# A change to a kernel

A Trainium2 kernel in Tile. Each change is traced through the code before it is run; then its result is given, and at the end why.

## The inputs

From the reference program:

~~~python
D_MODEL = 1024
BATCH = 1
SEQ = 2048
DEPTH = 1
EXPAND = 2
D_MIX = EXPAND * D_MODEL
GROUP_W = D_MIX // 2
RET_HEADS = 8
RET_HEAD_DIM = GROUP_W // RET_HEADS
CHUNK = 128
ROPE_THETA = 10000.0
POOL_WINDOWS = (2, 4, 8, 16)
N_POOL = len(POOL_WINDOWS)
POOL_C = GROUP_W // N_POOL
N_PROJ = 6
EPS = 1e-6
kernel_name = "hybrid_retention_pool_parallel_heads"
_drawn_inputs = setup_inputs
def setup_inputs(seed: int = 0) -> dict:
    key = jax.random.key(seed)
    ks = jax.random.split(key, 10)
    x = jax.random.normal(ks[0], (BATCH, SEQ, D_MODEL), jnp.float32)
    offs = jax.random.randint(ks[1], (BATCH, 1), 0, 1024, dtype=jnp.int32)
    positions = (offs + jnp.arange(SEQ, dtype=jnp.int32)[None, :]).astype(jnp.int32)
    w_in = jax.random.normal(ks[2], (DEPTH, D_MODEL, N_PROJ * GROUP_W), jnp.float32) * D_MODEL ** -0.5
    w_out = jax.random.normal(ks[3], (DEPTH, D_MIX, D_MODEL), jnp.float32) * D_MIX ** -0.5
    pool_w = jax.random.normal(ks[4], (DEPTH, N_POOL, POOL_C, POOL_C), jnp.float32) * POOL_C ** -0.5
    pool_scale = 1.0 + 0.1 * jax.random.normal(ks[5], (DEPTH, GROUP_W), jnp.float32)
    ret_norm_g = 1.0 + 0.02 * jax.random.normal(ks[6], (DEPTH, GROUP_W), jnp.float32)
    pre_norm_g = 1.0 + 0.02 * jax.random.normal(ks[7], (DEPTH, D_MODEL), jnp.float32)
    post_norm_g = 1.0 + 0.02 * jax.random.normal(ks[8], (DEPTH, D_MODEL), jnp.float32)
    return {"x": x, "positions": positions, "w_in": w_in, "w_out": w_out,
            "pool_w": pool_w, "pool_scale": pool_scale, "ret_norm_g": ret_norm_g,
            "pre_norm_g": pre_norm_g, "post_norm_g": post_norm_g}
def setup_inputs(seed=0):
    import zlib
    import numpy as np
    out = dict(_drawn_inputs(seed))
    spreads = {}
    factors = {}
    for name, (base, spread) in spreads.items():
        noise = np.random.default_rng([zlib.crc32(name.encode()), seed]).standard_normal(out[name].shape)
        drawn = base * np.exp(spread * noise) if base else spread * noise
        out[name] = __import__('jax').numpy.asarray(drawn.astype(out[name].dtype))
    for name, factor in factors.items():
        out[name] = (out[name] * factor).astype(out[name].dtype)
    return out
~~~

## The kernel

This version passes the check below.

~~~python
import math
from contextlib import ExitStack
import numpy as np
import concourse.bass as bass
import concourse.tile as tile
from concourse import mybir
from concourse._compat import with_exitstack
F32 = mybir.dt.float32
F32R = mybir.dt.float32r
I32 = mybir.dt.int32
AF = mybir.ActivationFunctionType
ALU = mybir.AluOpType
P = 128
SEQ = 2048
DM = 1024
KT = DM // P
KH = KT // 2
BLK = 512
NBLK = SEQ // BLK
CPB = BLK // P
HEADS = 8
HD = 128
FT = 16
EPS = 1e-6
NX, NXH, NT = 13, 6, 16
WINDOWS = (2, 4, 8, 16)
HIST = 16
MAGIC = 12582912.0
RSQRT_SEED = 1597463007.0
PI_SAFE = 3.1415925
GAMMAS = [1.0 - 2.0 ** (-5.0 - h) for h in range(HEADS)]
C_ID, C_TRI, C_G2, C_EPS, C_CNT, C_INVF, C_SGN, C_HPI = 0, 128, 256, 264, 272, 336, 337, 338
C_W = 339
def _two_pi_parts():
    rest = 2.0 * math.pi
    parts = []
    for _ in range(3):
        m, e = math.frexp(rest)
        part = math.ldexp(math.floor(m * 256.0), e - 8)
        parts.append(part)
        rest -= part
    parts.append(float(np.float32(rest)))
    return parts
def _constants():
    c = np.zeros((P, C_W), np.float64)
    idx = np.arange(P, dtype=np.float64)
    c[:, C_ID:C_ID + P] = np.eye(P)
    c[:, C_TRI:C_TRI + P] = idx[:, None] <= idx[None, :]
    for h, g in enumerate(GAMMAS):
        c[:, C_G2 + h] = g ** (P - 1.0 - idx) * HD ** -0.5
        c[:, C_EPS + h] = EPS * g ** (-2.0 * (idx + 1.0))
    for i, w in enumerate(WINDOWS):
        c[:, C_CNT + i * HIST:C_CNT + (i + 1) * HIST] = 1.0 / np.minimum(np.arange(HIST) + 1.0, w)
    half = HD // 2
    expo = -(np.arange(half, dtype=np.float32) / np.float32(half))
    c[:, C_INVF] = np.tile(10000.0 ** expo.astype(np.float64), 2)
    c[:, C_SGN] = np.where(idx < half, -1.0, 1.0)
    c[:, C_HPI] = math.pi / 2.0
    return c.astype(np.float32)
PRODUCTS = {1: ("a", True), 6: ("b", True), 2: ("a", False), 5: ("c", True), 7: ("b", False),
            4: ("b", False), 3: ("c", False)}
@with_exitstack
def layer_kernel(ctx: ExitStack, tc: tile.TileContext, x, xt, pos, wt, wut, wo, pw, cols, postg, const, out):
    nc = tc.nc
    kp = ctx.enter_context(tc.tile_pool(name="kp", bufs=1))
    res = ctx.enter_context(tc.tile_pool(name="res", bufs=1))
    wp = ctx.enter_context(tc.tile_pool(name="wp", bufs=1))
    tmp = ctx.enter_context(tc.tile_pool(name="tmp", bufs=1))
    sml = ctx.enter_context(tc.tile_pool(name="sml", bufs=3))
    ps = ctx.enter_context(tc.tile_pool(name="ps", bufs=1, space=bass.MemoryType.PSUM))
    dr = ctx.enter_context(tc.tile_pool(name="dr", bufs=1, space=bass.MemoryType.DRAM))
    warm = kp.tile([P, 1], F32, name="warm")
    nc.vector.memset(warm, 0.0)
    nc.scalar.activation(out=warm, in_=warm, func=AF.Silu)
    cst = kp.tile([P, C_W], F32, name="cst")
    col = kp.tile([P, 3 * KT], F32, name="col")
    ones = kp.tile([P, P], F32, name="ones")
    ident = cst[:, C_ID:C_ID + P]
    tri4 = cst[:, C_TRI:C_TRI + P].unsqueeze(1).broadcast_to([P, CPB, P])
    wf = [dr.tile([P, DM], F32, name=f"wf{f}", tag=f"wf{f}") for f in range(KT)]
    yd = [dr.tile([P, FT, BLK], F32, name=f"yd{b}", tag=f"yd{b}") for b in range(NBLK)]
    part = [dr.tile([P, DM], F32, name=f"part{s}", tag=f"part{s}") for s in range(SEQ // P)]
    state = [kp.tile([P, HD], F32, name=f"state{h}", tag=f"state{h}") for h in range(HEADS)]
    hist = [kp.tile([P, HIST], F32, name=f"hist{f}", tag=f"hist{f}") for f in range(KT)]
    def X(name):
        return wp.tile([P, BLK], F32, name=name, tag="x", bufs=NX)
    def XH(name):
        return wp.tile([P, BLK], F32, name=name, tag="xh", bufs=NXH)
    def T(name):
        return tmp.tile([P, BLK + HIST], F32, name=name, tag="t", bufs=NT)
    def acc(name):
        return ps.tile([P, BLK], F32, name=name, tag="acc", bufs=4)
    def rps(name):
        return ps.tile([P, BLK], F32, name=name, tag="rt", bufs=4)
    def r32(ap):
        return ap.bitcast(F32R)
    def rsqrt(v, n, name):
        y = sml.tile([P, n], F32, name=f"y_{name}", tag=f"rsy{n}")
        t = sml.tile([P, n], F32, name=f"t_{name}", tag=f"rst{n}")
        nc.vector.tensor_scalar(out=y.bitcast(I32), in0=v.bitcast(I32), scalar1=-0.5, scalar2=RSQRT_SEED,
                                op0=ALU.mult, op1=ALU.add)
        for _ in range(3):
            nc.vector.scalar_tensor_tensor(out=t, in0=y, scalar=-0.5, in1=v, op0=ALU.mult, op1=ALU.mult)
            nc.vector.tensor_tensor(out=t, in0=t, in1=y, op=ALU.mult)
            nc.vector.scalar_tensor_tensor(out=y, in0=t, scalar=1.5, in1=y, op0=ALU.add, op1=ALU.mult)
        return y
    def split(hi, lo, val, eng=None):
        nc.scalar.copy(out=r32(hi), in_=val)
        (eng or nc.vector).tensor_tensor(out=r32(lo), in0=val, in1=hi, op=ALU.subtract)
    slots = []
    def slot():
        if slots:
            for stage in slots.pop(0):
                stage()
    def later(i, stage):
        while len(slots) <= i:
            slots.append([])
        slots[i].append(stage)
    class Resident:
        def __init__(self, n):
            self.n, self.raw, self.hi, self.lo = n, {}, {}, {}
        def tile(self, name):
            return res.tile([P, DM], F32, name=f"{name}_{self.n}", tag="rl", bufs=15)
        def pair(self, name):
            return [self.tile(f"{name}_{q}") for q in range(2)]
        def at(self, p, j):
            s = slice((j % 2) * BLK, (j % 2 + 1) * BLK)
            return r32(self.hi[p][j // 2][:, s]), r32(self.lo[p][j // 2][:, s])
        def combine(self, b11, b12, b21, b22):
            def op(eng, name, a, b, alu):
                t = self.pair(name)
                for q in range(2):
                    if b is b12 or a is b12:
                        for j in range(2):
                            s = slice(j * BLK, (j + 1) * BLK)
                            aa = a[2 * q + j] if a is b12 else a[q][:, s]
                            bb = b[2 * q + j] if b is b12 else b[q][:, s]
                            eng.tensor_tensor(out=t[q][:, s], in0=aa, in1=bb, op=alu)
                    else:
                        eng.tensor_tensor(out=t[q], in0=a[q], in1=b[q], op=alu)
                return t
            t1 = op(nc.gpsimd, "t1", b11, b12, ALU.subtract)
            t2 = op(nc.vector, "t2", b22, t1, ALU.add)
            self.split(1, b11)
            t4 = op(nc.vector, "t4", b21, t2, ALU.subtract)
            self.split(6, t2)
            t3 = op(nc.gpsimd, "t3", b12, b22, ALU.subtract)
            self.split(2, b21)
            self.split(5, t1)
            self.split(7, t3)
            self.split(4, t4, nc.gpsimd)
            self.split(3, b22)
        def split(self, p, val, eng=None):
            self.hi[p], self.lo[p] = [], []
            for q in range(2):
                hi = res.tile([P, DM], F32, name=f"rh{p}{q}_{self.n}", tag="rh", bufs=14)
                lo = self.tile(f"rl{p}{q}")
                split(hi, lo, val[q], eng)
                self.hi[p].append(hi)
                self.lo[p].append(lo)
    def load_h(r, b0, b1):
        b11 = r.pair("b11")
        b12 = [X(f"b12_{r.n}_{j}") for j in range(KH)]
        for q in range(2):
            nc.sync.dma_start(out=b11[q], in_=xt[b0, q])
            for j in range(2):
                nc.sync.dma_start(out=b12[2 * q + j], in_=xt[b1, q][:, j * BLK:(j + 1) * BLK])
        b22, b21 = r.pair("b22"), r.pair("b21")
        for q in range(2):
            nc.sync.dma_start(out=b22[q], in_=xt[b1, 2 + q])
        for q in range(2):
            nc.sync.dma_start(out=b21[q], in_=xt[b0, 2 + q])
        return b11, b12, b21, b22
    def resident_h(r, loaded, b0, b1):
        b11, b12, b21, b22 = loaded
        def scale(ap, k, b):
            nc.vector.scalar_tensor_tensor(out=ap, in0=ap, scalar=col[:, k:k + 1], in1=rb[b],
                                           op0=ALU.mult, op1=ALU.mult)
        half = [slice(j * BLK, (j + 1) * BLK) for j in range(2)]
        for j in range(KH):
            scale(b11[j // 2][:, half[j % 2]], j, b0)
            scale(b12[j], j, b1)
        for t, b in ((b22, b1), (b21, b0)):
            for j in range(KH):
                scale(t[j // 2][:, half[j % 2]], KH + j, b)
        r.combine(b11, b12, b21, b22)
    def resident_o(n, f0):
        r = Resident(n)
        def load(name, f, c0):
            t = r.pair(name)
            for q in range(2):
                nc.sync.dma_start(out=t[q].rearrange("p (f c) -> p f c", f=2),
                                  in_=wo[f + 2 * q:f + 2 * q + 2, :, c0:c0 + BLK].rearrange("f p c -> p f c"))
            return t
        b11 = load("b11", f0, 0)
        b12 = [X(f"b12_{n}_{j}") for j in range(KH)]
        for j in range(KH):
            nc.sync.dma_start(out=b12[j], in_=wo[f0 + j, :, BLK:2 * BLK])
        b22 = load("b22", f0 + KH, BLK)
        b21 = load("b21", f0 + KH, 0)
        r.combine(b11, b12, b21, b22)
        return r
    class Unit:
        def __init__(self, name, quads, uses):
            self.name, self.quads, self.uses = name, quads, uses
            self.op, self.bank = {}, {}
        def load(self):
            self.raw = {}
            for q in ("21", "22", "11", "12"):
                t = X(f"a{q}_{self.name}")
                view = self.quads[q]
                dst = t if len(view.shape) == 2 else t.rearrange("p (f t) -> p f t", f=KH)
                nc.sync.dma_start(out=dst, in_=view)
                self.raw[q] = t
        def add(self, k, a, b, eng):
            t = X(f"s{k}_{self.name}")
            eng.tensor_tensor(out=t, in0=a, in1=b, op=ALU.add)
            self.raw[k] = t
        def split(self, p, k, eng=None):
            hi, lo = XH(f"h{p}_{self.name}"), X(f"l{p}_{self.name}")
            split(hi, lo, self.raw.pop(k), eng)
            self.op[p] = (hi, lo)
        def prep(self, i):
            raw = self.raw
            if i == 0:
                self.add("S1", raw["21"], raw["22"], nc.gpsimd)
                self.add("S3", raw["11"], raw["21"], nc.gpsimd)
            elif i == 1:
                self.add("S2", raw["S1"], raw["11"], nc.vector)
                self.split(1, "11")
            elif i == 2:
                self.add("S4", raw["S2"], raw["12"], nc.gpsimd)
                self.split(6, "S2")
            elif i == 3:
                self.split(2, "12")
            elif i == 4:
                self.split(5, "S1")
            elif i == 5:
                self.split(7, "S3")
            elif i == 7:
                self.split(4, "22", nc.gpsimd)
            elif i == 8:
                self.split(3, "S4")
        def product(self, p, r):
            bank, opens = PRODUCTS[p]
            if opens:
                self.bank[bank] = acc(f"{bank}_{self.name}")
            o = self.bank[bank]
            whi, wlo = self.op.pop(p)
            for j in range(KH):
                ws = slice(j * P, (j + 1) * P)
                wh, wl = r32(whi[:, ws]), r32(wlo[:, ws])
                mh, ml = r.at(p, j)
                more = {"skip_group_check": not opens}
                nc.tensor.matmul(o, wh, mh, start=opens and j == 0, stop=False, **more)
                nc.tensor.matmul(o, wh, ml, start=False, stop=False, **more)
                nc.tensor.matmul(o, wl, mh, start=False, stop=j == KH - 1, **more)
            n = self.name
            if p == 1:
                self.x1 = T(f"x1_{n}")[:, :BLK]
                nc.scalar.copy(out=self.x1, in_=o)
            elif p == 6:
                nc.vector.tensor_tensor(out=o, in0=o, in1=self.x1, op=ALU.subtract)
                self.u2 = T(f"u2_{n}")[:, :BLK]
                nc.scalar.copy(out=self.u2, in_=o)
            elif p == 2:
                self.uses["11"](o, True)
            elif p == 5:
                self.x5 = T(f"x5_{n}")[:, :BLK]
                nc.scalar.copy(out=self.x5, in_=o)
            elif p == 7:
                def c22(dst):
                    nc.vector.tensor_tensor(out=dst, in0=o, in1=self.x5, op=ALU.subtract)
                self.uses["22"](c22, False)
            elif p == 4:
                self.uses["21"](o, True)
            elif p == 3:
                def c12(dst):
                    nc.vector.tensor_tensor(out=dst, in0=o, in1=self.u2, op=ALU.subtract)
                self.uses["12"](c12, False)
    def landed(c, in_psum, name):
        if in_psum:
            t = T(name)[:, :BLK]
            nc.scalar.copy(out=t, in_=c)
            return t
        t = T(name)[:, :BLK]
        c(t)
        return t
    def stats_rows(b, tiles):
        ss = sml.tile([P, 2 * CPB], F32, name=f"ss{b}", tag="ss", bufs=4)
        for st in range(CPB):
            for j in range(2):
                r = tiles(st, j)
                nc.sync.dma_start(out=r, in_=x[b * BLK + st * P:b * BLK + (st + 1) * P, j * BLK:(j + 1) * BLK])
                nc.scalar.activation(out=r, in_=r, func=AF.Square, accum_out=ss[:, 2 * st + j:2 * st + j + 1])
        return ss
    def first_stats(loaded):
        b11, b12, b21, b22 = loaded
        ss = rps("ss")
        n = 0
        for b, tiles in ((0, b11), (1, b12), (1, b22), (0, b21)):
            for j in range(KH):
                src = tiles[j] if tiles is b12 else tiles[j // 2][:, (j % 2) * BLK:(j % 2 + 1) * BLK]
                sq = T(f"sq{n}")[:, :BLK]
                nc.scalar.activation(out=sq, in_=src, func=AF.Square)
                for c in range(CPB):
                    nc.tensor.matmul(ss[:, CPB * b + c:CPB * b + c + 1], sq[:, c * P:(c + 1) * P], ones[:, 0:1],
                                     start=n == 0 and c == 0, stop=n == 4 * KH - 1 and c == CPB - 1,
                                     skip_group_check=True)
                n += 1
        return [ss[:, CPB * b:CPB * (b + 1)] for b in range(2)]
    def row_sums(b, ss):
        v = sml.tile([P, CPB], F32, name=f"rs{b}", tag="rs")
        s2 = ss.rearrange("p (s j) -> p s j", j=2)
        nc.vector.tensor_tensor(out=v, in0=s2[:, :, 0], in1=s2[:, :, 1], op=ALU.add)
        return v
    def scale_h(b, ss):
        v = sml.tile([P, CPB], F32, name=f"ms{b}", tag="ms")
        nc.vector.tensor_scalar(out=v, in0=ss, scalar1=1.0 / DM, scalar2=EPS, op0=ALU.mult, op1=ALU.add)
        rs = rsqrt(v, CPB, f"h{b}")
        dg = T(f"dg{b}")
        dg3 = dg[:, :BLK].rearrange("p (s t) -> p s t", s=CPB)
        nc.vector.tensor_tensor(out=dg3, in0=ident.unsqueeze(1).broadcast_to([P, CPB, P]),
                                in1=rs.unsqueeze(2).broadcast_to([P, CPB, P]), op=ALU.mult)
        return dg
    rb = {}
    def spread_h(b, dg):
        o = rps(f"rb{b}")
        nc.tensor.matmul(o, ones, dg[:, :BLK], start=True, stop=True)
        rb[b] = T(f"rb{b}")[:, :BLK]
        nc.vector.tensor_copy(out=rb[b], in_=o)
    tabs = {}
    def tables(b):
        pi = T(f"pos{b}")[:, :BLK].bitcast(I32)
        nc.sync.dma_start(out=pi, in_=pos[:, b * BLK:(b + 1) * BLK].broadcast_to([P, BLK]))
        ang, kk = T(f"ang{b}")[:, :BLK], T(f"kk{b}")[:, :BLK]
        nc.vector.tensor_scalar(out=ang, in0=pi, scalar1=cst[:, C_INVF:C_INVF + 1], scalar2=None, op0=ALU.mult)
        nc.vector.tensor_scalar(out=kk, in0=ang, scalar1=1.0 / (2.0 * math.pi), scalar2=MAGIC,
                                op0=ALU.mult, op1=ALU.add)
        nc.vector.tensor_scalar(out=kk, in0=kk, scalar1=MAGIC, scalar2=None, op0=ALU.subtract)
        for c in _two_pi_parts():
            nc.vector.scalar_tensor_tensor(out=ang, in0=kk, scalar=-c, in1=ang, op0=ALU.mult, op1=ALU.add)
        nc.vector.tensor_scalar(out=ang, in0=ang, scalar1=PI_SAFE, scalar2=-PI_SAFE, op0=ALU.min, op1=ALU.max)
        cs = tmp.tile([P, BLK], F32, name=f"cos{b}", tag="cos", bufs=2)
        sn = tmp.tile([P, BLK], F32, name=f"sin{b}", tag="sin", bufs=2)
        nc.scalar.activation(out=sn, in_=ang, func=AF.Sin, scale=cst[:, C_SGN:C_SGN + 1])
        nc.scalar.activation(out=kk, in_=ang, func=AF.Abs)
        nc.scalar.activation(out=cs, in_=kk, func=AF.Sin, scale=-1.0, bias=cst[:, C_HPI:C_HPI + 1])
        tabs[b] = cs, sn
    def rope(c, in_psum, b, name):
        o = T(f"rot_{name}")[:, :BLK]
        if in_psum:
            p = c
        else:
            c(o)
            p = o
        sw = T(f"sw_{name}")[:, :BLK]
        nc.scalar.copy(out=sw[0:64, :], in_=p[64:128, :])
        nc.scalar.copy(out=sw[64:128, :], in_=p[0:64, :])
        nc.vector.tensor_tensor(out=o, in0=p, in1=tabs[b][0], op=ALU.mult)
        nc.gpsimd.tensor_tensor(out=sw, in0=sw, in1=tabs[b][1], op=ALU.mult)
        nc.vector.tensor_tensor(out=o, in0=o, in1=sw, op=ALU.add)
        return o
    chunks = [slice(c * P, (c + 1) * P) for c in range(CPB)]
    class Head:
        def __init__(self, h, b):
            self.h, self.b, self.n = h, b, f"{h}_{b}"
            self.gam = GAMMAS[h] ** P
        def scores(self):
            n = self.n
            tp = rps(f"kt{n}")
            for c in chunks:
                nc.tensor.transpose(out=tp[:, c], in_=self.k[:, c], identity=ident)
            sp = rps(f"sp{n}")
            for c in chunks:
                nc.tensor.matmul(sp[:, c], self.k[:, c], self.q[:, c], start=True, stop=True)
            self.kn = T(f"kn{n}")[:, :BLK]
            nc.scalar.copy(out=self.kn, in_=tp)
            self.sT = T(f"sT{n}")[:, :BLK]
            nc.vector.scalar_tensor_tensor(out=self.sT.rearrange("p (c t) -> p c t", c=CPB),
                                           in0=sp.rearrange("p (c t) -> p c t", c=CPB),
                                           scalar=1.0 / self.gam, in1=tri4, op0=ALU.mult, op1=ALU.mult)
        def values(self):
            tp = rps(f"vt{self.n}")
            for c in chunks:
                nc.tensor.transpose(out=tp[:, c], in_=self.vT[:, c], identity=ident)
            self.v = T(f"vn{self.n}")[:, :BLK]
            nc.vector.tensor_scalar(out=self.v, in0=tp, scalar1=cst[:, C_G2 + self.h:C_G2 + self.h + 1],
                                    scalar2=None, op0=ALU.mult)
        def states(self):
            n, b, h = self.n, self.b, self.h
            kv = rps(f"kv{n}")
            self.r = [state[h]]
            n_kv = CPB - 1 if b == NBLK - 1 else CPB
            for i in range(n_kv):
                c = chunks[i]
                nc.tensor.matmul(kv[:, c], self.kn[:, c], self.v[:, c], start=True, stop=True)
            for i in range(CPB - 1):
                r = tmp.tile([P, HD], F32, name=f"r{n}_{i}", tag="r", bufs=6)
                if i == 0 and b == 0:
                    nc.vector.tensor_copy(out=r, in_=kv[:, chunks[i]])
                else:
                    nc.vector.scalar_tensor_tensor(out=r, in0=self.r[-1], scalar=self.gam, in1=kv[:, chunks[i]],
                                                   op0=ALU.mult, op1=ALU.add)
                self.r.append(r)
            self.last = kv[:, chunks[-1]] if n_kv == CPB else None
        def outputs(self):
            n, b, h = self.n, self.b, self.h
            op = rps(f"op{n}")
            for i, c in enumerate(chunks):
                first = b == 0 and i == 0
                nc.tensor.matmul(op[:, c], self.sT[:, c], self.v[:, c], start=True, stop=first)
                if not first:
                    nc.tensor.matmul(op[:, c], self.q[:, c], self.r[i], start=False, stop=True)
            if self.last is not None:
                nc.vector.scalar_tensor_tensor(out=state[h], in0=self.r[CPB - 1], scalar=self.gam, in1=self.last,
                                               op0=ALU.mult, op1=ALU.add)
            bst = sml.tile([P, CPB, 6], F32, name=f"bst{n}", tag="bst")
            mv = sml.tile([P, CPB, 2], F32, name=f"mv{n}", tag="mv")
            for i, c in enumerate(chunks):
                nc.vector.bn_stats(out=bst[:, i, :], in_=op[:, c])
                nc.vector.bn_aggr(out=mv[:, i, :], in_=bst[:, i, :])
            var = sml.tile([P, CPB], F32, name=f"var{n}", tag="var")
            nc.vector.tensor_scalar(out=var, in0=mv[:, :, 1], scalar1=cst[:, C_EPS + h:C_EPS + h + 1],
                                    scalar2=None, op0=ALU.add)
            rs = rsqrt(var, CPB, f"o{n}")
            self.on = T(f"on{n}")[:, :BLK]
            for i, c in enumerate(chunks):
                nc.vector.tensor_scalar(out=self.on[:, c], in0=op[:, c], scalar1=mv[:, i, 0:1],
                                        scalar2=rs[:, i:i + 1], op0=ALU.subtract, op1=ALU.mult)
        def gated(self):
            tp = rps(f"ot{self.n}")
            for c in chunks:
                nc.tensor.transpose(out=tp[:, c], in_=self.on[:, c], identity=ident)
            nc.vector.scalar_tensor_tensor(out=self.sg, in0=tp, scalar=col[:, KT + self.h:KT + self.h + 1],
                                           in1=self.sg, op0=ALU.mult, op1=ALU.mult)
            nc.gpsimd.dma_start(out=yd[self.b][:, self.h, :], in_=self.sg)
    def w_quads(f1, f2):
        lo, hi = slice(0, BLK), slice(BLK, 2 * BLK)
        return {"11": f1[:, lo], "12": f1[:, hi], "21": f2[:, lo], "22": f2[:, hi]}
    def head_units(h, b0, b1):
        p0, p1 = Head(h, b0), Head(h, b1)
        def q0(c, i):
            p0.q = rope(c, i, b0, f"q{p0.n}")
        def q1(c, i):
            p1.q = rope(c, i, b1, f"q{p1.n}")
        def k0(c, i):
            p0.k = rope(c, i, b0, f"k{p0.n}")
        def k1(c, i):
            p1.k = rope(c, i, b1, f"k{p1.n}")
        def q1_last(c, i):
            q1(c, i)
            later(1, p0.scores)
            later(3, p1.scores)
        def silu(p, c, i):
            p.sg = T(f"sg{p.n}")[:, :BLK]
            if not i:
                c(p.sg)
                c = p.sg
            nc.scalar.activation(out=p.sg, in_=c, func=AF.Silu)
        def v0(c, i):
            p0.vT = landed(c, i, f"vT{p0.n}")
            later(1, p0.values)
            later(2, p0.states)
            later(4, p0.outputs)
            later(7, p0.gated)
        def v1(c, i):
            p1.vT = landed(c, i, f"vT{p1.n}")
            later(1, p1.values)
            later(2, p1.states)
            later(4, p1.outputs)
            later(7, p1.gated)
        def g0(c, i):
            silu(p0, c, i)
        def g1(c, i):
            silu(p1, c, i)
        return [Unit(f"qk{h}_{b0}", w_quads(wt[h], wt[HEADS + h]), {"11": q0, "12": q1_last, "21": k0, "22": k1}),
                Unit(f"vg{h}_{b0}", w_quads(wt[2 * HEADS + h], wt[3 * HEADS + h]),
                     {"11": v0, "12": v1, "21": g0, "22": g1})]
    def pool_unit(f, b0, b1):
        g = f // 2
        win, E = WINDOWS[g], BLK + HIST
        sg, ub = {}, {}
        def gate(b):
            def use(c, i):
                t = T(f"gp{f}_{b}")[:, :BLK]
                if not i:
                    c(t)
                    c = t
                nc.scalar.activation(out=t, in_=c, func=AF.Silu)
                sg[b] = t
                mix(b)
            return use
        def values(b):
            def use(c, i):
                u = T(f"ub{f}_{b}")
                nc.vector.tensor_copy(out=u[:, :HIST], in_=hist[f])
                if i:
                    nc.scalar.copy(out=u[:, HIST:], in_=c)
                else:
                    c(u[:, HIST:])
                nc.vector.tensor_copy(out=hist[f], in_=u[:, BLK:])
                ub[b] = u
                mix(b)
            return use
        def mix(b):
            if b not in sg or b not in ub:
                return
            n, u = f"{f}_{b}", ub[b]
            src, step = u, 1
            while step < win:
                dst = T(f"w{n}_{step}")
                s0 = 2 * step - 1
                nc.gpsimd.tensor_tensor(out=dst[:, s0:], in0=src[:, s0:], in1=src[:, s0 - step:E - step], op=ALU.add)
                src, step = dst, 2 * step
            mx = T(f"mx{n}")[:, :BLK]
            nc.vector.scalar_tensor_tensor(out=mx, in0=src[:, HIST:], scalar=1.0 / win, in1=u[:, HIST:],
                                           op0=ALU.mult, op1=ALU.subtract)
            if b == 0:
                c0 = C_CNT + g * HIST
                nc.vector.tensor_tensor(out=mx[:, :HIST], in0=src[:, HIST:2 * HIST], in1=cst[:, c0:c0 + HIST],
                                        op=ALU.mult)
                nc.vector.tensor_tensor(out=mx[:, :HIST], in0=mx[:, :HIST], in1=u[:, HIST:2 * HIST],
                                        op=ALU.subtract)
            nc.vector.scalar_tensor_tensor(out=mx, in0=mx, scalar=col[:, 2 * KT + f:2 * KT + f + 1], in1=sg[b],
                                           op0=ALU.mult, op1=ALU.mult)
            nc.gpsimd.dma_start(out=yd[b][:, KT + f, :], in_=mx)
        return Unit(f"up{f}_{b0}", w_quads(wf[f], wt[4 * HEADS + f]),
                    {"11": values(b0), "12": values(b1), "21": gate(b0), "22": gate(b1)})
    pg = []
    def y_quads(s, f0):
        b, c0 = s // CPB, (s % CPB) * P
        return [yd[b][:, f0 + KH * k:f0 + KH * (k + 1), c0:c0 + P] for k in range(2)]
    def out_unit(s, f0, last):
        a1, a2 = y_quads(s, f0), y_quads(s + 1, f0)
        quads = {"11": a1[0], "12": a1[1], "21": a2[0], "22": a2[1]}
        rows = {"1": s, "2": s + 1}
        n = f"o{s}_{f0}"
        def place(t, q):
            j = int(q[1]) - 1
            return t[rows[q[0]]][:, j * BLK:(j + 1) * BLK]
        def store(q):
            def use(c, i):
                t = landed(c, i, f"pt{q}_{n}")
                nc.gpsimd.dma_start(out=place(part, q), in_=t)
            return use
        if not last:
            return Unit(n, quads, {q: store(q) for q in quads})
        o = {}
        s2 = sml.tile([P, 4], F32, name=f"s2_{n}", tag="s2")
        def total(q):
            def use(c, i):
                pt = T(f"pt{q}_{n}")[:, :BLK]
                nc.sync.dma_start(out=pt, in_=place(part, q))
                if i:
                    t = T(f"ot{q}_{n}")[:, :BLK]
                    nc.vector.tensor_tensor(out=t, in0=c, in1=pt, op=ALU.add)
                else:
                    t = landed(c, i, f"ot{q}_{n}")
                    nc.gpsimd.tensor_tensor(out=t, in0=t, in1=pt, op=ALU.add)
                o[q] = t
                k = 2 * (int(q[0]) - 1) + int(q[1]) - 1
                nc.scalar.activation(out=pt, in_=t, func=AF.Square, scale=1.0 / 32.0, accum_out=s2[:, k:k + 1])
                if len(o) == 4:
                    finish()
            return use
        def finish():
            v = sml.tile([P, 2], F32, name=f"ov{n}", tag="ov")
            s3 = s2.rearrange("p (s j) -> p s j", j=2)
            nc.vector.scalar_tensor_tensor(out=v, in0=s3[:, :, 0], scalar=EPS, in1=s3[:, :, 1],
                                           op0=ALU.add, op1=ALU.add)
            rs = rsqrt(v, 2, f"f{n}")
            for q in ("11", "22", "21", "12"):
                k, j = int(q[0]) - 1, int(q[1]) - 1
                t = o[q]
                row = rows[q[0]]
                xr = T(f"xr{q}_{n}")[:, :BLK]
                nc.sync.dma_start(out=xr, in_=x[row * P:(row + 1) * P, j * BLK:(j + 1) * BLK])
                nc.vector.scalar_tensor_tensor(out=t, in0=t, scalar=rs[:, k:k + 1], in1=pg[j],
                                               op0=ALU.mult, op1=ALU.mult)
                nc.gpsimd.tensor_tensor(out=t, in0=t, in1=xr, op=ALU.add)
                nc.sync.dma_start(out=out[row * P:(row + 1) * P, j * BLK:(j + 1) * BLK], in_=t)
        return Unit(n, quads, {q: total(q) for q in quads})
    def load_pool(g, tile):
        r, phi, plo = (tile(f"pw{k}{g}")[:, :BLK] for k in "rhl")
        nc.sync.dma_start(out=r, in_=pw[g])
        split(phi, plo, r, nc.gpsimd)
        return phi, plo
    def load_fold(g, dh, wide):
        n = f"{g}{dh}"
        if wide:
            r, hi, lo = (res.tile([P, DM], F32, name=f"wu{k}{n}", tag="rh", bufs=14) for k in "rhl")
            nc.sync.dma_start(out=r, in_=wut[2 * g + dh])
            split(hi, lo, r, nc.gpsimd)
            return [(hi[:, ct * BLK:(ct + 1) * BLK], lo[:, ct * BLK:(ct + 1) * BLK]) for ct in range(2)]
        out = []
        for ct in range(2):
            r, hi, lo = (T(f"wu{k}{n}{ct}")[:, :BLK] for k in "rhl")
            nc.sync.dma_start(out=r, in_=wut[2 * g + dh][:, ct * BLK:(ct + 1) * BLK])
            split(hi, lo, r, nc.gpsimd)
            out.append((hi, lo))
        return out
    def fold_pool_weights(g, dh, pool, w):
        phi, plo = pool
        fold = [T(f"wf{g}{j}{dh}")[:, :BLK] for j in range(2)]
        for kk in range(2):
            o = acc(f"wf{g}_{dh}{kk}")
            for e in range(2):
                for ct in range(2):
                    whi, wlo = w[ct]
                    d0 = (2 * kk + e) * P
                    ds = slice(d0, d0 + P)
                    cs = slice(ct * 256, (ct + 1) * 256)
                    oe = o[:, e * 256:(e + 1) * 256]
                    nc.tensor.matmul(oe, r32(whi[:, ds]), r32(phi[:, cs]), start=(ct == 0), stop=False)
                    nc.tensor.matmul(oe, r32(whi[:, ds]), r32(plo[:, cs]), start=False, stop=False)
                    nc.tensor.matmul(oe, r32(wlo[:, ds]), r32(phi[:, cs]), start=False, stop=(ct == 1))
            for j in range(2):
                nc.scalar.copy(out=fold[j][:, kk * 256:(kk + 1) * 256].rearrange("p (e c) -> p e c", e=2),
                               in_=o.rearrange("p (e c) -> p e c", e=2)[:, :, j * P:(j + 1) * P])
        for j in range(2):
            nc.gpsimd.dma_start(out=wf[2 * g + j][:, dh * BLK:(dh + 1) * BLK], in_=fold[j])
    def mixer_units(b0, b1, lead):
        units = []
        pool = [pool_unit(f, b0, b1) for f in range(KT)]
        for h in range(HEADS):
            units += head_units(h, b0, b1)
            if h >= lead:
                units.append(pool.pop(0))
        return units + pool
    nc.vector.memset(ones, 1.0)
    for f in range(KT):
        nc.vector.memset(hist[f], 0.0)
    def first():
        pools = {0: load_pool(0, X)}
        wide = {(0, dh): load_fold(0, dh, True) for dh in range(2)}
        nc.sync.dma_start(out=cst, in_=const)
        nc.sync.dma_start(out=col, in_=cols)
        r = Resident(0)
        raws = load_h(r, 0, 1)
        line[0][2].load()
        ss = first_stats(raws)
        for dh in range(2):
            fold_pool_weights(0, dh, pools[0], wide[0, dh])
        for b in range(2):
            spread_h(b, scale_h(b, ss[b]))
        pools[1] = load_pool(1, T)
        resident_h(r, raws, 0, 1)
        for k in range(6):
            line[0][2].prep(k)
        tables(0)
        tables(1)
        for g in range(1, 4):
            if g > 1:
                pools[g] = load_pool(g, T)
            for dh in range(2):
                fold_pool_weights(g, dh, pools[g], load_fold(g, dh, False))
        return r
    def second():
        r = Resident(1)
        resident_h(r, load_h(r, 2, 3), 2, 3)
        return r
    def third():
        for j, tag in enumerate(("cos", "sin")):
            t = tmp.tile([P, BLK], F32, name=f"pg{j}", tag=tag, bufs=2)
            nc.sync.dma_start(out=t, in_=postg[:, j * BLK:(j + 1) * BLK].broadcast_to([P, BLK]))
            pg.append(t)
        return resident_o(2, 0)
    def stats_next(b):
        ss = stats_rows(b, lambda st, j: T(f"xs{b}_{st}{j}")[:, :BLK])
        later(4, lambda: spread_h(b, scale_h(b, row_sums(b, ss))))
    NS = SEQ // P
    phases = [
        (first, mixer_units(0, 1, 2)),
        (second, mixer_units(2, 3, 2)),
        (third, [out_unit(s, 0, False) for s in range(0, NS, 2)]),
        (lambda: resident_o(3, KT), [out_unit(s, KT, True) for s in range(0, NS, 2)]),
    ]
    extra = {(0, len(phases[0][1]) - 2): {0: lambda: stats_next(2), 3: lambda: stats_next(3)},
             (0, len(phases[0][1]) - 1): {2: lambda: tables(2), 4: lambda: tables(3)}}
    line = [(ph, i, u) for ph, (_, units) in enumerate(phases) for i, u in enumerate(units)]
    for n, (ph, i, u) in enumerate(line):
        nxt = line[n + 1][2] if n + 1 < len(line) else None
        same = nxt is not None and line[n + 1][0] == ph
        if i == 0:
            r = phases[ph][0]()
            nxt.load()
            u.product(1, r)
        for at, p in enumerate((6, 2, 5, 7, 1, 4, 3)):
            if p != 1:
                u.product(p, r)
            elif same:
                nxt.product(1, r)
            slot()
            extra.get((ph, i), {}).get(at, lambda: None)()
            if at < 2:
                u.prep(7 + at)
            if nxt is not None:
                if at < 6:
                    nxt.prep(at)
                elif same and n + 2 < len(line):
                    line[n + 2][2].load()
    while slots:
        slot()
def kernel(x, positions, w_in, w_out, pool_w, pool_scale, ret_norm_g, pre_norm_g, post_norm_g):
    import concourse.bacc as _bacc
    from concourse.bass_utils import run_bass_kernel_spmd as _run
    c = np.ascontiguousarray
    xs = np.asarray(x).reshape(SEQ, DM)
    win = np.asarray(w_in).reshape(DM, 6, DM)
    xt = xs.reshape(NBLK, BLK, KT // 2, 2, P).transpose(0, 2, 4, 3, 1).reshape(NBLK, KT // 2, P, DM)
    sel = win[:, [0, 1, 2, 3, 5], :].reshape(KT, P, 5, HEADS, HD)
    wt = sel.transpose(2, 3, 1, 0, 4).reshape(5 * HEADS, P, DM)
    wut = win[:, 4, :].reshape(2, BLK, 4, 2, P).transpose(2, 0, 4, 3, 1).reshape(KT, P, DM)
    pw = np.asarray(pool_w).reshape(4, 2, P, 256).transpose(0, 2, 1, 3).reshape(4, P, BLK)
    cols = np.concatenate([np.asarray(a).reshape(KT, P).T for a in (pre_norm_g, ret_norm_g, pool_scale)], axis=1)
    arrays = {
        "x": c(xs), "xt": c(xt), "pos": c(np.asarray(positions).reshape(1, SEQ)), "wt": c(wt),
        "wut": c(wut),
        "wo": c(np.asarray(w_out).reshape(FT, P, DM)), "pw": c(pw), "cols": c(cols),
        "postg": c(np.asarray(post_norm_g).reshape(1, DM)), "const": _constants(),
    }
    nc = _bacc.Bacc("TRN2", target_bir_lowering=False, num_devices=1)
    arrays = {f"in_{k}": a for k, a in arrays.items()}
    args = [nc.dram_tensor(k, a.shape, mybir.dt.from_np(a.dtype), kind="ExternalInput").ap()
            for k, a in arrays.items()]
    args.append(nc.dram_tensor("out_0", (SEQ, DM), F32, kind="ExternalOutput").ap())
    with tile.TileContext(nc) as tc:
        layer_kernel(tc, *args)
    r = _run(nc, [arrays], core_ids=[0])
    return r.results[0]["out_0"].reshape(1, SEQ, DM)
~~~

## The check

Each version is built for the chip and then run in the instruction-level simulator with its race detector on. The run must end, and the outputs must be finite and agree with the reference within bounds. A version can fail by a data race, a semaphore race, a deadlock, NaN or inf, wrong values, a read of memory that it has not written, or a refusal by the build. The simulator fills memory that was never written with NaN and refuses most reads of bytes that still belong to an earlier tile. Tile gives a tile its slot at its first write; tiles of one tag take their slots in the order in which the code first writes them, while other ready work may be reordered; a deadlock over slots is found when the kernel is built. The race detector takes semaphore waits and drains, with what follows from them, as order. Queue order serves between TensorE's matmuls and transposes, except in the row-tile case below; on another engine it does not order a compute instruction's write after an earlier compute instruction's read, whatever the distance. It also counts as data races, when nothing orders them, two engines on one PSUM bank and 32-partition quadrant, reads included; two matmuls from different row tiles of one tiling mode into one bank and quadrant; and two Pool instructions in which different Q7 cores both read or both write the same 16 partitions, the cores being counted from each operand's start partition. A wait on an engine's compute instruction covers its earlier compute instructions. Most reads of SBUF or PSUM bytes last written under another tensor's name are refused, padding included.

## Change 1, to the kernel above

~~~diff
--- before.py
+++ after.py
@@ -296,18 +296,19 @@
         return ss
     def first_stats(loaded):
         b11, b12, b21, b22 = loaded
-        ss = rps("ss")
-        n = 0
+        ss, total = rps("ss"), {}
         for b, tiles in ((0, b11), (1, b12), (1, b22), (0, b21)):
             for j in range(KH):
                 src = tiles[j] if tiles is b12 else tiles[j // 2][:, (j % 2) * BLK:(j % 2 + 1) * BLK]
-                sq = T(f"sq{n}")[:, :BLK]
+                sq = T(f"sq{b}_{j}")[:, :BLK]
                 nc.scalar.activation(out=sq, in_=src, func=AF.Square)
-                for c in range(CPB):
-                    nc.tensor.matmul(ss[:, CPB * b + c:CPB * b + c + 1], sq[:, c * P:(c + 1) * P], ones[:, 0:1],
-                                     start=n == 0 and c == 0, stop=n == 4 * KH - 1 and c == CPB - 1,
-                                     skip_group_check=True)
-                n += 1
+                if b in total:
+                    nc.vector.tensor_tensor(out=sq, in0=sq, in1=total[b], op=ALU.add)
+                total[b] = sq
+        for b in (1, 0):
+            for c in range(CPB):
+                nc.tensor.matmul(ss[:, CPB * b + c:CPB * b + c + 1], total[b][:, c * P:(c + 1) * P], ones[:, 0:1],
+                                 start=True, stop=True)
         return [ss[:, CPB * b:CPB * (b + 1)] for b in range(2)]
     def row_sums(b, ss):
         v = sml.tile([P, CPB], F32, name=f"rs{b}", tag="rs")
@@ -581,25 +582,22 @@
                 nc.gpsimd.tensor_tensor(out=t, in0=t, in1=xr, op=ALU.add)
                 nc.sync.dma_start(out=out[row * P:(row + 1) * P, j * BLK:(j + 1) * BLK], in_=t)
         return Unit(n, quads, {q: total(q) for q in quads})
-    def load_pool(g, tile):
-        r, phi, plo = (tile(f"pw{k}{g}")[:, :BLK] for k in "rhl")
+    def load_pool(g):
+        r = T(f"pwr{g}")[:, :BLK]
         nc.sync.dma_start(out=r, in_=pw[g])
-        split(phi, plo, r, nc.gpsimd)
+        return r
+    def load_fold(g, dh):
+        r = res.tile([P, DM], F32, name=f"wur{g}{dh}", tag="rh", bufs=14)
+        nc.sync.dma_start(out=r, in_=wut[2 * g + dh])
+        return r
+    def split_pool(g, r, eng):
+        phi, plo = (T(f"pw{k}{g}")[:, :BLK] for k in "hl")
+        split(phi, plo, r, eng)
         return phi, plo
-    def load_fold(g, dh, wide):
-        n = f"{g}{dh}"
-        if wide:
-            r, hi, lo = (res.tile([P, DM], F32, name=f"wu{k}{n}", tag="rh", bufs=14) for k in "rhl")
-            nc.sync.dma_start(out=r, in_=wut[2 * g + dh])
-            split(hi, lo, r, nc.gpsimd)
-            return [(hi[:, ct * BLK:(ct + 1) * BLK], lo[:, ct * BLK:(ct + 1) * BLK]) for ct in range(2)]
-        out = []
-        for ct in range(2):
-            r, hi, lo = (T(f"wu{k}{n}{ct}")[:, :BLK] for k in "rhl")
-            nc.sync.dma_start(out=r, in_=wut[2 * g + dh][:, ct * BLK:(ct + 1) * BLK])
-            split(hi, lo, r, nc.gpsimd)
-            out.append((hi, lo))
-        return out
+    def split_fold(g, dh, r, eng):
+        hi, lo = (res.tile([P, DM], F32, name=f"wu{k}{g}{dh}", tag="rh", bufs=14) for k in "hl")
+        split(hi, lo, r, eng)
+        return [(hi[:, ct * BLK:(ct + 1) * BLK], lo[:, ct * BLK:(ct + 1) * BLK]) for ct in range(2)]
     def fold_pool_weights(g, dh, pool, w):
         phi, plo = pool
         fold = [T(f"wf{g}{j}{dh}")[:, :BLK] for j in range(2)]
@@ -632,29 +630,33 @@
     for f in range(KT):
         nc.vector.memset(hist[f], 0.0)
     def first():
-        pools = {0: load_pool(0, X)}
-        wide = {(0, dh): load_fold(0, dh, True) for dh in range(2)}
         nc.sync.dma_start(out=cst, in_=const)
+        raw_p, raw_w = {0: load_pool(0)}, {}
+        raw_w[0, 0], raw_w[0, 1] = load_fold(0, 0), load_fold(0, 1)
         nc.sync.dma_start(out=col, in_=cols)
+        tables(0)
         r = Resident(0)
         raws = load_h(r, 0, 1)
-        line[0][2].load()
+        for g in range(1, 4):
+            raw_p[g] = load_pool(g)
+            for dh in range(2):
+                raw_w[g, dh] = load_fold(g, dh)
+        def fold(g, eng):
+            pool = split_pool(g, raw_p[g], eng)
+            for dh in range(2):
+                fold_pool_weights(g, dh, pool, split_fold(g, dh, raw_w[g, dh], eng))
+        fold(0, nc.vector)
+        tables(1)
         ss = first_stats(raws)
-        for dh in range(2):
-            fold_pool_weights(0, dh, pools[0], wide[0, dh])
         for b in range(2):
             spread_h(b, scale_h(b, ss[b]))
-        pools[1] = load_pool(1, T)
+        fold(1, nc.gpsimd)
+        line[0][2].load()
         resident_h(r, raws, 0, 1)
+        fold(2, nc.gpsimd)
         for k in range(6):
             line[0][2].prep(k)
-        tables(0)
-        tables(1)
-        for g in range(1, 4):
-            if g > 1:
-                pools[g] = load_pool(g, T)
-            for dh in range(2):
-                fold_pool_weights(g, dh, pools[g], load_fold(g, dh, False))
+        fold(3, nc.gpsimd)
         return r
     def second():
         r = Resident(1)
~~~

### Trace

1. The diff, in its order.
 - `first_stats`: the 64 PSUM column matmuls become a VectorE running sum in `sq` tiles (tag `t`, 16 slots), then 8 matmuls into `ss` (tag `rt`).
 - `load_pool`: now only a DMA into one `t` tile, `pwr{g}`; the X variant goes.
 - `load_fold`: now only a DMA into one `[P, DM]` tile, `wur{g}{dh}`, tag `rh`, `bufs=14`, for every g.
 - `split_pool`: new, writes two `t` tiles.
 - `split_fold`: new, writes two `rh` tiles, `wuh` and `wul`, for every g. Before, g = 1, 2, 3 used `t` tiles of half width.
 - `first()`: `cst` is loaded first, `tables(0)` and `tables(1)` move up, all raw weights are loaded before any fold, folds 0 and 1 stand before `resident_h`, fold 2 after it, fold 3 after the six preps. `line[0][2].load()` moves down to just before `resident_h`.

2. `first_stats`. For b = 0 the tiles are b11 (j = 0..3), then b21 (j = 0..3); for b = 1, b12 then b22. Names `sq{b}_{j}` repeat across the two halves, with each call making a new tile. First trip: b = 0, j = 0, `total` is empty, so `total[0]` is the square itself. Trip j = 1: `sq` is squared, then `sq + total[0]` is written over `sq`. After four trips `total[0]` stays live across the eight trips of b = 1, then the last four trips finish it. At any time about three `t` tiles are live here, so the order of first writes is not blocked by this function. Each of the 8 matmuls has `start=True, stop=True` on its own column of one bank. Does a later `start` spoil an earlier column? The Trainium skill's PSUM page says `first_mm` clears bits over the zero region, not data, and no column is added to afterwards. Columns 0..3 hold b = 0 and 4..7 hold b = 1, as the returned slices expect. `ones` is memset before `first()`. The values are right.

3. `tables(0)` before the loads of x. It reads `cst[:, C_INVF...]`, C_SGN and C_HPI. The line `nc.sync.dma_start(out=cst, in_=const)` is now first in `first()`, so the writer precedes the readers and Tile places the wait. `cos` and `sin` have 2 buffers each and take blocks 0 and 1, as before. This closes.

4. `t` tiles held for long. `pwr0..3` are four raw tiles. `pwr0` is released after fold 0, `pwr1` after fold 1; `pwr2` and `pwr3` stay through `resident_h`. `rb0` and `rb1` stay until the scaling ends. In a middle stretch, fold 1 holds pwr1, pwr2, pwr3, rb0, rb1, `pwh1`, `pwl1` and two `fold` tiles: 9 of 16. No shortage of `t` appears in `first()`.

5. `x` tiles. `load_h` takes 4 for b12; `line[0][2].load()` takes 4 more. Three pool tiles no longer use the tag, so the demand falls. `b12` is released by `combine`, whose splits do not wait on the unit's preps for data. Nothing tightens here.

6. `rh` tiles, `bufs=14`, in the order of first writes. Loads write wur00, wur01, then wur10, wur11, wur20, wur21, wur30, wur31: 8 slots. Fold 0 writes wuh00, wul00, wuh01, wul01: 12 in total. `wur00` and `wur01` are last read by their own splits, and the hi and lo tiles are last read by fold 0's matmuls, so those six slots come back. Live: wur10, wur11, wur20, wur21, wur30, wur31, which is 6.

7. Fold 1 writes four more: at most 10 live. When it ends, wur10, wur11 and its four pairs come back. Live before `resident_h`: wur20, wur21, wur30, wur31, which is 4 of 14, so 10 are free.

8. `resident_h` calls `r.combine`, which calls `self.split` for p = 1, 6, 2, 5, 7, 4, 3. Each call runs `hi = res.tile([P, DM], ..., tag="rh", bufs=14)` for q = 0 and 1: 7 × 2 = 14 tiles. The first 10 (p = 1, 6, 2, 5, 7) fit. The 11th, `rh40_0`, needs a slot. Who could give one? The residents are read by every unit of the phase through `r.at(p, j)`, so their last reader is in the last of the phase's 24 units. The other four slots hold wur20, wur21, wur30 and wur31.

9. Can `wur20` be released first? Its only reader is `split_fold(2, 0, ...)`: `nc.scalar.copy(out=r32(hi), in_=val)` writes `wuh20`, and the subtract reads `val` too. `wuh20` is itself an `rh` tile, and `fold(2, nc.gpsimd)` stands after `resident_h(r, raws, 0, 1)` in the code. Tiles of one tag are first written in code order, so `wuh20` comes after all 14 resident tiles. So `rh40_0` waits for wur20's release, wur20's release waits for `wuh20`, and `wuh20` waits for its turn after `rh40_0`.

10. Could other work free a slot all the same, or a reordering of ready work break the ring? Suppose the raw tiles were already gone: the 14 residents would then fill all 14 slots, and `wuh20` would need one of them. A resident tile of product p is released only after the last unit of phase 0 has read it. With `lead` 2, the pool units f = 4 and 5 load `wf[4]` and `wf[5]`, which fold 2 writes, and those units come before the last unit. Each would wait on fold 2, and fold 2 on the last unit. A ring stands under this order as well, so no schedule with `bufs=14` gets through.

11. The remaining tag in `resident_h`, `rl` with 15 slots, is taken as before by the raws, t1..t4 and the lo tiles. The change adds nothing to it. Its space and that of `rh` do not grow, so there is no new allocation total to sum. The eng arguments `nc.vector` and `nc.gpsimd` work on SBUF operands only, legal for both.

12. Weighing. The sums, PSUM flags, tables and `t` tiles close. The `rh` tag does not: 4 raw tiles held plus 14 residents make 18 for 14 slots, and the release of the four depends on tiles later in the same tag. This is certain on every schedule and lies in slot allocation, so it is found when the kernel is built, before any value or race could matter. The forecast is a deadlock over slots.

Verdict before the run: it deadlocks (chance of passing: 2 in 100).

### Result

The version deadlocked.

~~~text
DeadlockException: Deadlock detected!
Tile h3_qk0_0_831 (needed by I-833, InstTensorCopy from kernel.py::108) is waiting for a slot of tag 'xh' of pool 'wp' (bufs=6); all of that tag's slots are held by h1_qk0_0_663, h2_qk0_0_673, h4_qk0_0_804, h5_qk0_0_677, h6_qk0_0_669, h7_qk0_0_681.
Tile rh40_0_561 (needed by I-563, InstTensorCopy from kernel.py::108) is waiting for a slot of tag 'rh' of pool 'res' (bufs=14); all of that tag's slots are held by rh10_0_511, rh11_0_515, rh20_0_537, rh21_0_541, rh50_0_545, rh51_0_549, rh60_0_523, rh61_0_527, rh70_0_553, rh71_0_557, wur20_195, wur21_197, wur30_201, wur31_203.
If the tiles on a line above must be live at the same time, raise bufs= for their tag or give some of them another tag.
  line 730, in kernel: with tile.TileContext(nc) as tc:
~~~

## Trying a fix

Steps 8 and 9 found it: `rh40_0` waits while ten resident tiles and `wur20`, `wur21`, `wur30`, `wur31` hold all 14 `rh` slots. The `xh` line follows from it: product 1's `acc` tile queues behind fold 2's. Folds 2 and 3 must precede `resident_h`.

~~~diff
--- before.py
+++ after.py
@@ -651,11 +651,10 @@
         for b in range(2):
             spread_h(b, scale_h(b, ss[b]))
-        fold(1, nc.gpsimd)
+        for g in range(1, 4):
+            fold(g, nc.gpsimd)
         line[0][2].load()
         resident_h(r, raws, 0, 1)
-        fold(2, nc.gpsimd)
         for k in range(6):
             line[0][2].prep(k)
-        fold(3, nc.gpsimd)
         return r
     def second():
~~~

Every `wur`, `wuh` and `wul` tile now has its last reader before the first resident write, so the 14 residents find 14 slots; the raws plus fold 0 need 12 at most. In `t`, the two `rb` tiles beside a fold's raw, split and output tiles stay well under 16, and `acc` rotates through its four. No pool grows. What remains is a fault in the moved statistics or tables that the deadlock hid. Chance of passing: 92 in 100.

The patched version passed the check.

The run confirms that the `rh` ring is gone and, with it, the `xh` wait; it was not made on a chip. The patch cures the fault and keeps the early loads, but gives up the placing of fold 2 between `resident_h` and the preps and of fold 3 after the preps. "Folds 2 and 3 must precede `resident_h`" is too strong: giving the split tiles another tag is an untested alternative. The message names no `acc` tile, so that link is only likely.

## Why change 1 failed

The rule comes from the stated slot behaviour: tiles of one tag are first written in code order, so a held tile can block the tag when its last reader needs a later tile of that same tag. In the kernel before the change only g = 0 used `rh`, six tiles, and it was folded before `resident_h`; g = 1, 2 and 3 used `t` tiles. Moving `fold(1, nc.gpsimd)` has no part in the fault.

On a chip. The build stops while the instructions are being ordered, so no program exists and nothing reaches a chip.

The trace in hindsight. Steps 8 and 9 decided it and hold. One phrase is false: step 7 says "wur10, wur11 and its four pairs come back"; `split_fold` makes one hi and one lo tile per dh, so fold 1 has two pairs, four tiles. The step's totals stand: 6 + 4 = 10 live, less 2 + 4 = 6, leaves 4. Step 10's case, in which the raw tiles are already gone, is a supposition and was not run. The trace did not foresee the `xh` wait, which likely follows from the `rh` ring. Its closings on `first_stats`, `tables` and tag `t` were not tested by the build failure; the patched version keeps the lines of `first_stats` and `tables` and passes, though folds 2 and 3 stand elsewhere among the `t` tiles.

To carry over. When a change loads raw tiles early into the tag of tiles that live for a whole phase, count the raw tiles still held at the first of those long-lived writes. Also check whether their last reader must first write a later tile of the same tag.
